# A change to a kernel

A Trainium2 kernel in raw Bass. Each change is traced through the code before it is run; then its result is given, and at the end why.

## The inputs

From the reference program:

~~~python
D_MODEL = 1024
BATCH = 1
SEQ = 256
DEPTH = 1
CHUNK = 64
Q_BLOCK = 128
DSA_HEADS = 8
DSA_HEAD_DIM = D_MODEL // DSA_HEADS
IDX_HEADS = 8
IDX_DIM = 64
IDX_TOPK_MAX = 256
GLA_HEADS = 4
GLA_DK = D_MODEL // 2 // GLA_HEADS
GLA_DV = D_MODEL // GLA_HEADS
GATE_RANK = 16
GATE_TAU = 16.0
N_EXPERTS = 32
TOP_K = 4
D_FF = D_MODEL
SWIGLU_LIMIT = 7.0
SWIGLU_ALPHA = 1.702
EXPERT_BLOCK = 128
EPS = 1e-6
IN_SIZES = (DSA_HEADS * DSA_HEAD_DIM, DSA_HEADS * DSA_HEAD_DIM, DSA_HEADS * DSA_HEAD_DIM,
            IDX_HEADS * IDX_DIM, IDX_DIM, IDX_HEADS,
            GLA_HEADS * GLA_DK, GLA_HEADS * GLA_DK, GLA_HEADS * GLA_DV, GLA_HEADS * GLA_DV,
            GATE_RANK, D_MODEL, D_MODEL)
IN_WIDTH = sum(IN_SIZES)
kernel_name = 'hybrid_dsa_gla_moe_adaln_block'
_drawn_inputs = setup_inputs
def setup_inputs(seed: int = 0) -> dict:
    key = jax.random.key(seed)
    ks = jax.random.split(key, 24)
    D = D_MODEL
    def nrm(k, shape, scale):
        return jax.random.normal(k, shape, jnp.float32) * scale
    return {
        'x': nrm(ks[0], (BATCH, SEQ, D), 1.0),
        'c': nrm(ks[1], (BATCH, D), 1.0),
        'w_ada': nrm(ks[2], (DEPTH, D, 6 * D), D ** -0.5),
        'b_ada': nrm(ks[3], (DEPTH, 6 * D), 0.02),
        'norm1_g': 1.0 + nrm(ks[4], (DEPTH, D), 0.02),
        'w_in': nrm(ks[5], (DEPTH, D, IN_WIDTH), D ** -0.5),
        'w_gate_lr': nrm(ks[6], (DEPTH, GATE_RANK, GLA_HEADS * GLA_DK), GATE_RANK ** -0.5),
        'b_gate': nrm(ks[7], (DEPTH, GLA_HEADS * GLA_DK), 0.1),
        'gla_norm_g': 1.0 + nrm(ks[8], (DEPTH, GLA_DV), 0.02),
        'w_branch_a': nrm(ks[9], (DEPTH, DSA_HEADS * DSA_HEAD_DIM, D), (DSA_HEADS * DSA_HEAD_DIM) ** -0.5),
        'w_branch_b': nrm(ks[10], (DEPTH, GLA_HEADS * GLA_DV, D), (GLA_HEADS * GLA_DV) ** -0.5),
        'w_out': nrm(ks[11], (DEPTH, D, D), D ** -0.5),
        'norm2_g': 1.0 + nrm(ks[12], (DEPTH, D), 0.02),
        'router_w': nrm(ks[13], (DEPTH, D, N_EXPERTS), D ** -0.5),
        'router_b': nrm(ks[14], (DEPTH, N_EXPERTS), 0.01),
        'w_gate_up': nrm(ks[15], (DEPTH, N_EXPERTS, D, 2 * D_FF), D ** -0.5),
        'b_gate_up': nrm(ks[16], (DEPTH, N_EXPERTS, 2 * D_FF), 0.02),
        'w_down': nrm(ks[17], (DEPTH, N_EXPERTS, D_FF, D), D_FF ** -0.5),
        'b_down': nrm(ks[18], (DEPTH, N_EXPERTS, D), 0.02),
        'final_g': 1.0 + nrm(ks[19], (D,), 0.02),
    }
def setup_inputs(seed=0):
    import zlib
    import numpy as np
    out = dict(_drawn_inputs(seed))
    spreads = {}
    factors = {'gla_norm_g': 3.889,
     'b_gate_up': 6.732,
     'b_down': 8.0,
     'final_g': 7.897,
     'router_b': 3.764}
    for name, (base, spread) in spreads.items():
        noise = np.random.default_rng([zlib.crc32(name.encode()), seed]).standard_normal(out[name].shape)
        drawn = base * np.exp(spread * noise) if base else spread * noise
        out[name] = __import__('jax').numpy.asarray(drawn.astype(out[name].dtype))
    for name, factor in factors.items():
        out[name] = (out[name] * factor).astype(out[name].dtype)
    return out
~~~

## The kernel

This version passes the check below. Parts that the changes do not touch are left out, as marked.

~~~python
import itertools
import math
from contextlib import ExitStack
import concourse.bass as bass
from concourse import mybir
F32 = mybir.dt.float32
I32 = mybir.dt.int32
BF16 = mybir.dt.bfloat16
ALU = mybir.AluOpType
ACT = mybir.ActivationFunctionType
AX = mybir.AxisListType
ds = bass.ds
P = 128
CHUNK = 64
EPS = 1e-6
IDX_DIM = 64
GATE_TAU = 16.0
TOP_K = 4
LIMIT = 7.0
ALPHA = 1.702
GATE_MOST = LIMIT / (1.0 + math.exp(-ALPHA * LIMIT))
HIDDEN = -1.0e30
GONE = -3.0e38
PAD = -2.0e38
SLOTS = 64
PLAN = (
# ... lines 27 to 44 left out
NUMBER = {name: n for n, (name, _) in enumerate(PLAN)}
TAKER = dict(PLAN)
FIRST = ["ada0", "ada1", "ada2", "colA", "xT0", "xT2", "ada3", "colB", "xT1", "xT3"]
TAKEN = [(name, TAKER[name]) for name in FIRST] + PLAN[10:]
OUT_COUNT = {name: 1 + sum(1 for _, w in TAKEN[:n] if w == who) for n, (name, who) in enumerate(TAKEN)}
PIECES = (
# ... lines 51 to 58 left out
PIECE_NO = {(kind, c): n for n, (kind, c, _) in enumerate(PIECES)}
def hybrid_block(nc, x, c, w_ada, b_ada, norm1_g, w_in, w_gate_lr, b_gate, gla_norm_g, w_branch_a, w_branch_b, w_out,
                 norm2_g, router_w, router_b, w_gate_up, b_gate_up, w_down, b_down, final_g, out):
    _, T, D = x.shape
    TT, KT = T // P, D // P
    H = D // P
    IH = 8
    GH = 4
    DV = D // GH
    NCH = T // CHUNK
    RANK = w_gate_lr.shape[1]
    E = w_gate_up.shape[1]
    MAXB = E + T * TOP_K // SLOTS
# ... lines 72 to 74 left out
    col, at = {}, 0
# ... lines 76 to 78 left out
    def columns(w, a, n):
        return w[0, :, a:a + n].rearrange("(k p) n -> p k n", p=P)
    def piece_source(kind, i):
        w = {"ada": w_ada, "wa": w_branch_a, "wb": w_branch_b, "wo": w_out}.get(kind, w_in)
        return columns(w, col.get(kind, 0) + 512 * i, 512)
    x2_store = nc.dram_tensor("x2_store", [T, D], F32, kind="Internal").ap()
    with ExitStack() as ctx:
        KB = 1024
        base = 16512
        def sb(name, at_kb, shape, dt=F32):
            return nc.alloc_sbuf_tensor_at(name, shape, dt, offset=base + int(at_kb * KB))
        def sem(name):
            return ctx.enter_context(nc.semaphore(name))
# ... lines 92 to 97 left out
        G = sb("G", 72, [P, GH * T])
        qe = sb("qe", 76, [P, GH, T])
        ke = sb("ke", 80, [P, GH, T])
        kd = sb("kd", 84, [P, GH, T])
        kdt = sb("kdt", 88, [P, TT, GH * P])
        S = [None, sb("S1", 72, [P, GH * DV]), sb("S2", 84, [P, GH * DV]), sb("S3", 92, [P, GH * DV])]
        z = sb("z", 84, [P, GH * T])
        wiT = sb("wiT", 88, [IH, T])
        softp = sb("softp", 88, [P, GH * T])
        reset = sb("reset", 92, [P, GH * T])
        AT = sb("AT", 96, [P, 512])
        qiT = sb("qiT", 98, [P, IH // 2, T])
# ... lines 110 to 114 left out
        qaT = sb("qaT", 120, [P, H, T])
        gaT = sb("gaT", 120, [P, KT, T])
        junk = sb("junk", 120, [P, D])
        kaT = sb("kaT", 128, [P, H, T])
        gmT = sb("gmT", 128, [P, KT, T])
        va = sb("va", 136, [P, TT, D])
        mergedT = sb("mergedT", 136, [P, KT, T])
        yb = sb("yb", 144, [P, TT, D])
        bgu = sb("bgu", 144, [3 * E, 2 * D])
        xn = sb("xn", 152, [P, TT, D])
        rel = [sb(f"rel{i}", 152 + 2 * i, [P, 512]) for i in range(2)]
        ojunk = sb("ojunk", 166, [P, DV])
        yaT = sb("yaT", 152, [P, H, T])
        ybT = sb("ybT", 160, [P, KT, T])
        h2T = sb("h2T", 160, [P, KT, T])
        wgl = sb("wgl", 160, [RANK, GH * P])
        wsm = sb("wsm", 162, [P, KT, P])
        lrT = sb("lrT", 167, [RANK, T])
        prob = [sb(f"prob{i}", 168 + 2 * i, [P, 512]) for i in range(4)]
        probT = [sb(f"probT{i}", 176 + 2 * i, [P, 512]) for i in range(4)]
        gt1 = sb("gt1", 168, [P, D])
        sc2g = sb("sc2g", 172, [P, D])
        sh2 = sb("sh2", 176, [P, D])
        gt2 = sb("gt2", 180, [P, D])
        score = [sb("score0", 184, [P, P]), sb("score1", 184.5, [P, T])]
        work = [[sb("work00", 185.5, [P, P]), sb("work01", 186, [P, P])],
                [sb("work10", 186.5, [P, T]), sb("work11", 187.5, [P, T])]]
        keep = [sb("keep0", 188.5, [P, P]), sb("keep1", 189, [P, T])]
        modq = [sb(f"modq{i}", 184 + 2 * i, [P, 512]) for i in range(2)]
        tmp = sb("tmp", 188, [P, 512])
        fgb = sb("fgb", 190, [P, D])
        ident = sb("ident", 194, [P, P])
        ones = sb("ones", 194.5, [P, P])
        inv32 = sb("inv32", 195, [P, P])
        stack = sb("stack", 197.0, [P, 32])
        before = sb("before", 195.5, [P, P])
        silc = sb("silc", 196, [P, KT, 32])
        gng = sb("gng", 200.75, [P, DV])
        wr = sb("wr", 201.75, [P, KT, E])
        rb = sb("rb", 202.75, [1, E])
        m_at = [203.0]
        def small(name, shape, dt=F32):
            n = 1
            for s in shape[1:]:
                n *= s
            t = sb(name, m_at[0], shape, dt)
            m_at[0] += (n * 4 + 31) // 32 * 32 / KB
            assert base + m_at[0] * KB <= 229368
            return t
        params = small("params", [P, 4 * KT + GH])
        ccol, bcol = params[:, 0:KT], params[:, KT:3 * KT]
        g1, bg = params[:, 3 * KT:4 * KT], params[:, 4 * KT:4 * KT + GH]
        csig = small("csig", [P, KT])
        gain1 = small("gain1", [P, KT])
        shift1 = small("shift1", [P, KT])
        wis = small("wis", [P, TT, IH])
        gsum = small("gsum", [P, GH, NCH])
        decay = small("decay", [P, GH, NCH])
        top8 = [small(f"top8_{i}", [P, 8]) for i in range(2)]
        mx = small("mx", [P, 24])
# ... lines 175 to 253 left out
        bank = [ctx.enter_context(nc.psum_tensor(f"bank{i}", [P, 512], F32)) for i in range(8)]
# ... lines 255 to 257 left out
        tile_full = sem("tile_full")
        out_act = sem("out_act")
        out_dve = sem("out_dve")
        piece_in = [sem(f"piece_in{i}") for i in range(NP2)]
        x_in, wsm_in, wgl_in, late_in = (sem(n) for n in ("x_in", "wsm_in", "wgl_in", "late_in"))
# ... lines 263 to 302 left out
        def tile(name):
            return bank[NUMBER[name] % 8]
        def wait_tile(eng, name):
            eng.wait_ge(tile_full, NUMBER[name] + 1)
        def wait_read(eng, name):
            if name.startswith("sum"):
                eng.wait_ge(modq_ready, int(name[3:]) + 1)
            else:
                wait_tile(eng, name)
        def wait_out(eng, name):
            eng.wait_ge(out_act if TAKER[name] == "A" else out_dve, OUT_COUNT[name])
        class Steps:
            def __init__(self, eng, own):
                self.eng, self.own, self.count, self.last = eng, own, {}, None
            def __call__(self, ins, signal=None):
                signal = signal or self.own
                ins.then_inc(signal, 1)
                self.count[signal.name] = self.count.get(signal.name, 0) + 1
                self.last = (signal, self.count[signal.name])
            def settle(self):
                self.eng.wait_ge(*self.last)
        block = ctx.enter_context(nc.Block())
        @block.sync
        def _(sp):
            def load_expert_piece(e, j):
                if j < 8:
                    w = w_gate_up[0, e, (j // 2) * 2 * P:(j // 2 + 1) * 2 * P, :].rearrange("(p r) n -> p r n", r=2)
                    sp.dma_start(gu_slot[j][:], w[:, j % 2, :]).then_inc(gu_in[j], 16)
                else:
                    i = j - 8
                    w = w_down[0, e, (i // 2) * 4 * P:(i // 2 + 1) * 4 * P, :].rearrange("(p r) n -> p r n", r=4)
                    sp.dma_start(dn_slot[i][:], w[:, 2 * (i % 2):2 * (i % 2) + 2, :]).then_inc(dn_in[i], 16)
            def land(e, n):
                w, rows, r = ((w_gate_up, slice(n * 2 * P, (n + 1) * 2 * P), 2) if n < 4 else
                              (w_down, slice((n - 4) * 4 * P, (n - 3) * 4 * P), 4))
                src = w[0, e, rows, :] if isinstance(e, int) else w[0, ds(e, 1), rows, :].rearrange("a p n -> (a p) n")
                sp.dma_start(landing[n % 3][:].rearrange("p a n -> p (a n)"),
                             src.rearrange("(p r) n -> p (r n)", r=r)).then_inc(unit_landed[n], 16)
            for n, (kind, i, last) in enumerate(PIECES):
                if n >= NP2:
                    wait_read(sp, PIECES[n - NP2][2])
                sp.dma_start(piece[n % NP2][:], piece_source(kind, i)).then_inc(piece_in[n % NP2], 16)
                if n == 3:
                    sp.dma_start(wsm[:, :, 0:96], columns(w_in, col["ki"], 96)).then_inc(wsm_in, 16)
                    sp.dma_start(wsm[:, :, 96:P], columns(w_in, col["lr"], 32)).then_inc(wsm_in, 16)
                if n == 4:
                    sp.dma_start(wgl[:], w_gate_lr[0]).then_inc(wgl_in, 16)
                if n == 7:
                    sp.dma_start(gng[:], gla_norm_g[0:1, :].to_broadcast([P, DV])).then_inc(late_in, 16)
                    sp.dma_start(wr[:], router_w[0].rearrange("(k p) n -> p k n", p=P)).then_inc(late_in, 16)
                    sp.dma_start(rb[:], router_b[0:1, :]).then_inc(late_in, 16)
                if kind in ("wa", "wb"):
                    wait_tile(sp, "o3")
                    load_expert_piece(0, 8 + 2 * (kind == "wb") + i)
            for j in range(8):
                user = [last for n, (_, _, last) in enumerate(PIECES) if n % NP2 == j // 2][-1]
                wait_read(sp, user)
                load_expert_piece(0, j)
            second_unit_in_place = [gu_in[1], gu_in[3], gu_in[5], gu_in[7], dn_in[1], dn_in[3]]
            for t in range(TT):
                sp.wait_ge(x2_ready, 2 * t + 2)
                sp.dma_start(x2_store[t * P:(t + 1) * P, :], xs[:, t, :]).then_inc(x2_kept, 16)
# ... lines 365 to 369 left out
            def expert_at(place):
                return sp.value_load(table_x[0:1, place:place + 1] if isinstance(place, int) else table_x[0:1, ds(place, 1)], min_val=0, max_val=E - 1)
            def land_rest(place):
                expert = expert_at(place)
                for n in range(3, 6):
                    sp.wait_ge(second_unit_in_place[n - 3], 16 * place + 16)
                    land(expert, n)
# ... lines 377 to 393 left out
            for t in range(TT):
                for q in range(2):
                    cols_ = slice(512 * q, 512 * q + 512)
                    sp.wait_ge(scaled_dve if t else scaled_act, q + 1)
                    sp.dma_start(out[0, t * P:(t + 1) * P, cols_], final[:, t, cols_]).then_inc(stored, 16)
# ... lines 399 to 481 left out
        def _(act):
            step = Steps(act, act_step)
            A = nc.scalar.activation
            act.dma_start(param_rows[0:KT, :], c[0].rearrange("(k p) -> k p", p=P)).then_inc(param_in, 16)
            act.dma_start(param_rows[KT:3 * KT, :], b_ada[0, 0:2 * D].rearrange("(k p) -> k p", p=P)).then_inc(param_in, 16)
            act.dma_start(param_rows[3 * KT:4 * KT, :], norm1_g[0].rearrange("(k p) -> k p", p=P)).then_inc(param_in, 16)
            act.dma_start(param_rows[4 * KT:4 * KT + GH, :], b_gate[0].rearrange("(h p) -> h p", p=P)).then_inc(param_in, 16)
            act.dma_start(xs[:], x[0].rearrange("(t p) n -> p t n", p=P)).then_inc(x_in, 16)
            def take(name, *ops):
                wait_tile(act, name)
                for n, (o, i, f, kw) in enumerate(ops):
                    ins = A(o, i, f, **kw)
                    if n == len(ops) - 1:
                        step(ins, out_act)
                    else:
                        step(ins)
            act.wait_ge(param_full, 1)
            step(A(params[:], bank[7][:, 0:4 * KT + GH], ACT.Copy), param_out)
            step.settle()
            step(A(csig[:], ccol, ACT.Sigmoid), csig_ready)
            act.wait_ge(x_in, 16)
            for t in range(TT):
                step(A(xn[:, t, :], xs[:, t, :], ACT.Square, accum_out=sq[:, t:t + 1]), xss_ready)
            act.wait_ge(xvar_ready, 1)
            step(A(root[:, 0:TT], sqe[:, 0:TT], ACT.Sqrt), xroot_ready)
            for i in range(4):
                take(f"ada{i}", (modp[i][:], tile(f"ada{i}")[:], ACT.Copy, {}))
            act.wait_ge(gain1_ready, 1)
            take("xT1", *[(hT[:, k, 0:P], tile("xT1")[:, (k % 4) * P:(k % 4 + 1) * P], ACT.Identity,
                           dict(scale=gain1[:, k:k + 1], bias=shift1[:, k:k + 1])) for k in range(4, 8)])
            take("small", (kiT[0:64, :], tile("small")[0:64, 0:T], ACT.Copy, {}),
                 (kiT[64:P, :], tile("small")[0:64, 0:T], ACT.Copy, {}),
                 (wiT[:], tile("small")[64:64 + IH, 0:T], ACT.Copy, dict(scale=float(IH) ** -0.5)),
                 (lrT[:], tile("small")[96:96 + RANK, 0:T], ACT.Copy, {}))
            for i in range(2):
                take(f"qi{i}", (qiT[:, 2 * i:2 * i + 2, :].rearrange("p a b -> p (a b)"), tile(f"qi{i}")[:], ACT.Copy,
                                dict(scale=IDX_DIM ** -0.5)))
            take("wi", (wis[:].rearrange("p t h -> p (t h)"), tile("wi")[:, 0:TT * IH], ACT.Copy, {}))
            for i in range(2):
                take(f"z{i}", *[(z[:, (2 * i + j) * T:(2 * i + j + 1) * T], tile(f"z{i}")[:, j * T:(j + 1) * T], ACT.Identity,
                                 dict(bias=bg[:, 2 * i + j:2 * i + j + 1])) for j in range(2)])
            step.settle()
            step(A(softp[:], z[:], ACT.Abs))
            step.settle()
            step(A(softp[:], softp[:], ACT.Exp, scale=-1.0))
            step.settle()
            step(A(softp[:], softp[:], ACT.Ln, bias=1.0), softp_ready)
            def take_qk(dst, kind, i):
                take(f"{kind}{i}", (dst[:, 2 * i:2 * i + 2, :].rearrange("p a b -> p (a b)"), tile(f"{kind}{i}")[:], ACT.Copy, {}))
            def take_rows(dst, kind, i):
                cc, t = divmod(i, TT)
                take(f"{kind}{i}", (dst[:, t, 512 * cc:512 * cc + 512], tile(f"{kind}{i}")[:], ACT.Copy, {}))
            take_qk(qaT, "qa", 0)
            take_qk(qaT, "qa", 1)
# ... lines 536 to 550 left out
            for t in range(TT):
                take(f"kdT{t}", (kdt[:, t, :], tile(f"kdT{t}")[:], ACT.Copy, {}))
            take("AT", (AT[:], tile("AT")[:], ACT.Copy, {}))
            take_qk(kaT, "ka", 2)
            take_qk(kaT, "ka", 3)
# ... lines 556 to 559 left out
            def exps(g):
                n, w = (4, P) if g < 2 else (2, 2 * P)
                act.wait_ge(nmx_ready, g + 1)
                for j in range(n):
                    ins = A(prob[g % 4][:, j * w:(j + 1) * w], prob[g % 4][:, j * w:(j + 1) * w], ACT.Exp,
                            bias=nmx[:, 4 * g + j:4 * g + j + 1], accum_out=esum[:, 4 * g + j:4 * g + j + 1])
                    step(ins, exp_ready if j == n - 1 else None)
            def gate_sig(i):
                cc, t = divmod(i, TT)
                wait_tile(act, f"gb{i}")
                step(A(yb[:, t, 512 * cc:512 * cc + 512], tile(f"gb{i}")[:], ACT.Sigmoid), gsig_ready)
            def take_probT(g):
                if g >= 4:
                    wait_tile(act, f"ya{g - 4}")
                take(f"pt{g}", (probT[g % 4][:], tile(f"pt{g}")[:], ACT.Copy, {}))
            def take_ya(i):
                t, half = divmod(i, 2)
                take(f"ya{i}", (yaT[:, 4 * half:4 * half + 4, t * P:(t + 1) * P],
                                tile(f"ya{i}")[:].rearrange("p (h q) -> p h q", h=4), ACT.Copy, {}))
# ... lines 579 to 604 left out
            def take_sig(dst, kind, i):
                take(f"{kind}{i}", (dst[:, 2 * i:2 * i + 2, :].rearrange("p a b -> p (a b)"), tile(f"{kind}{i}")[:], ACT.Sigmoid, {}))
            def take_T(dst, kind, i):
                t, half = divmod(i, 2)
                take(f"{kind}{i}", (dst[:, 4 * half:4 * half + 4, t * P:(t + 1) * P],
                                    tile(f"{kind}{i}")[:].rearrange("p (h q) -> p h q", h=4), ACT.Copy, {}))
# ... lines 611 to 621 left out
            def square_sum(t, cc):
                act.wait_ge(x2_ready, 2 * t + cc + 1)
                step.settle()
                step(A(junk[:, 0:512], xs[:, t, 512 * cc:512 * cc + 512], ACT.Square, accum_out=sq[:, 2 * cc + t:2 * cc + t + 1]),
                     x2ss_ready)
            def norm_root(t):
                act.wait_ge(x2var_ready, t + 1)
                step(A(root[:, t:t + 1], sqe[:, t:t + 1], ACT.Sqrt), x2root_ready)
            def take_partial(t):
                take(f"rp{t}", (rpart[:, t * P:(t + 1) * P], tile(f"rp{t}")[:, 0:P], ACT.Copy, {}))
# ... lines 632 to 657 left out
            act.wait_ge(wt_full, 1)
            A(wT[:], x_bank[:, 0:P], ACT.Copy).then_inc(wt_out, 1)
            act.wait_ge(tables_ready, 1)
            act.wait_ge(part_ready, 3 * TT)
            nb = act.value_load(table_n, min_val=E, max_val=MAXB)
            def act_block(g1_, g2_):
                act.wait_ge(gu_full, g1_)
                A(sig[:], gu_bank[0][:], ACT.Sigmoid, scale=ALPHA).then_inc(sig_ready, 1)
                if g2_ is not None:
                    act.wait_ge(gath_full, g2_)
                    A(gx[:], x_bank[:], ACT.Copy).then_inc(gx_out, 1)
                act.wait_ge(actT_full, g1_)
                A(actT[:].rearrange("p c s -> p (c s)"), a_bank[:], ACT.Copy).then_inc(actT_out, 1)
                if g2_ is not None:
                    act.wait_ge(gxT_full, g2_)
                    A(xg[:].rearrange("p j s -> p (j s)"), x_bank[:], ACT.Copy).then_inc(xg_out, 1)
                act.wait_ge(selwT_full, g1_)
                A(slot_w3[:], gu_bank[0][:, T:T + 3], ACT.Copy, accum_out=slot_w[:])
                act.wait_ge(sc_full, g1_)
                A((selT if g2_ is not None else selwT)[:], gu_bank[0][:, 0:T], ACT.Copy).then_inc(selw_out, 1)
                if g2_ is not None:
                    for i in range(3):
                        act.wait_ge(yrest_ready[i], g1_)
                        A(ypart[i][:], a_bank[:], ACT.Copy).then_inc(ypart_ready[i], 1)
            with act.Fori(0, act.snap(nb - 1)) as g:
                act_block(act.snap(g + 1), act.snap(g + 2))
# ... lines 684 to 698 left out
        def _(dve):
            V = nc.vector
            step = Steps(dve, dve_step)
            def chain(ins, signal=None):
                step(ins, signal)
                step.settle()
            def inverse_root(n, count, seen, var_ready, root_ready, first=0, done=None):
                c_ = slice(first, first + n)
                dve.wait_ge(*seen)
                chain(V.tensor_scalar(sqe[:, c_], sq[:, c_], 1.0 / count, EPS, ALU.mult, ALU.add), var_ready)
                dve.wait_ge(root_ready, 1 if n > 1 else first + 1)
                chain(V.reciprocal(rt_a[:, c_], root[:, c_]))
                chain(V.tensor_tensor(rt_b[:, c_], rt_a[:, c_], rt_a[:, c_], ALU.mult))
                chain(V.tensor_tensor(rt_b[:, c_], rt_b[:, c_], sqe[:, c_], ALU.mult))
                chain(V.tensor_scalar(rt_b[:, c_], rt_b[:, c_], -0.5, 1.5, ALU.mult, ALU.add))
                chain(V.tensor_tensor(rs[:, c_], rt_a[:, c_], rt_b[:, c_], ALU.mult), done)
# ... lines 715 to 725 left out
            def take_xT(i):
                t, half = divmod(i, 2)
                wait_tile(dve, f"xT{i}")
                for j in range(4):
                    k = 4 * half + j
                    step(V.tensor_scalar(hT[:, k, t * P:(t + 1) * P], tile(f"xT{i}")[:, j * P:(j + 1) * P],
                                         gain1[:, k:k + 1], shift1[:, k:k + 1], ALU.mult, ALU.add), out_dve if j == 3 else None)
            take_xT(0)
            take_xT(2)
            wait_tile(dve, "colB")
            chain(V.tensor_tensor(gain1[:, 4:8], tile("colB")[:, 0:4], bcol[:, KT + 4:2 * KT], ALU.add), out_dve)
            chain(V.tensor_tensor(gain1[:, 4:8], gain1[:, 4:8], g1[:, 4:8], ALU.mult), gain1_ready)
# ... lines 738 to 805 left out
            def logits(g):
# ... lines 807 to 813 left out
                L = prob[g % 4][:].rearrange("p (h s) -> p h s", h=n)
# ... lines 815 to 818 left out
            def normalize(g):
                n, w = (4, P) if g < 2 else (2, T)
                dve.wait_ge(exp_ready, g + 1)
                chain(V.reciprocal(erec[:, 4 * g:4 * g + n], esum[:, 4 * g:4 * g + n]))
                for j in range(n):
                    step(V.tensor_scalar(prob[g % 4][:, j * w:(j + 1) * w], prob[g % 4][:, j * w:(j + 1) * w],
                                         erec[:, 4 * g + j:4 * g + j + 1], None, ALU.mult), prob_ready if j == n - 1 else None)
            def gate(i):
                cc, t = divmod(i, TT)
                dst = yb[:, t, 512 * cc:512 * cc + 512]
                dve.wait_ge(gsig_ready, i + 1)
                chain(V.tensor_tensor(dst, tile(f"gb{i}")[:], dst, ALU.mult), out_dve)
                dst = dst.rearrange("p (h v) -> p h v", h=2)
                step(V.tensor_tensor(dst, dst, gng[:].unsqueeze(1).to_broadcast([P, 2, DV]), ALU.mult))
# ... lines 833 to 860 left out
            def take_sum(r):
                cols_ = slice(512 * (r % 2), 512 * (r % 2) + 512)
                dst = (gt1, sh2, sc2g, gt2)[r // 2][:, cols_]
                wait_tile(dve, f"ab{r}")
                if r // 2 == 2:
                    chain(V.tensor_tensor(dst, tile(f"ab{r}")[:], dst, ALU.mult))
                    step(V.tensor_tensor(dst, dst, fgb[:, cols_], ALU.add), out_dve)
                else:
                    step(V.tensor_tensor(dst, tile(f"ab{r}")[:], dst, ALU.add), out_dve)
            def take_wa(i):
                wait_tile(dve, f"wa{i}")
                wait_out(dve, f"ga{i}")
                step(V.tensor_tensor(mergedT[:, 2 * i:2 * i + 2, :].rearrange("p a b -> p (a b)"), tile(f"wa{i}")[:],
                                     gaT[:, 2 * i:2 * i + 2, :].rearrange("p a b -> p (a b)"), ALU.mult), out_dve)
            def take_wb(i):
                m = mergedT[:, 2 * i:2 * i + 2, :].rearrange("p a b -> p (a b)")
                wait_tile(dve, f"wb{i}")
                chain(V.tensor_tensor(tmp[:], tile(f"wb{i}")[:], gmT[:, 2 * i:2 * i + 2, :].rearrange("p a b -> p (a b)"),
                                      ALU.mult), out_dve)
                chain(V.tensor_tensor(m, m, tmp[:], ALU.add), merged_ready)
            def take_wo(i):
                cc, t = divmod(i, TT)
                xv = xs[:, t, 512 * cc:512 * cc + 512]
                wait_tile(dve, f"wo{i}")
                chain(V.tensor_tensor(tmp[:], tile(f"wo{i}")[:], gt1[:, 512 * cc:512 * cc + 512], ALU.mult), out_dve)
                chain(V.tensor_tensor(xv, xv, tmp[:], ALU.add), x2_ready)
                cols_ = slice(512 * cc, 512 * cc + 512)
                step(V.tensor_tensor(h2[:, t, cols_], xv, sc2g[:, cols_], ALU.mult))
            def second_norm(t):
                dve.wait_ge(x2ss_ready, 2 * t + 2)
                chain(V.tensor_tensor(sq[:, t:t + 1], sq[:, t:t + 1], sq[:, TT + t:TT + t + 1], ALU.add))
                inverse_root(1, D, (x2ss_ready, 2 * t + 2), x2var_ready, x2root_ready, first=t)
                for half in range(2):
                    cols_ = slice(512 * half, 512 * half + 512)
                    step(V.scalar_tensor_tensor(h2[:, t, cols_], h2[:, t, cols_], rs[:, t:t + 1], sh2[:, cols_],
                                                ALU.mult, ALU.add), h2_ready)
            def weigh(r):
                n = PIECE_NO["ada", 4 + r]
                w, dst = piece[n % NP2], modq[r % 2]
                dve.wait_ge(piece_in[n % NP2], 16 * (n // NP2 + 1))
                if r >= 2:
                    wait_tile(dve, f"ab{r - 2}")
                chain(V.tensor_scalar(dst[:], w[:, 0, :], csig[:, 0:1], None, ALU.mult))
                for k in range(1, KT):
                    chain(V.scalar_tensor_tensor(dst[:], w[:, k, :], csig[:, k:k + 1], dst[:], ALU.mult, ALU.add),
                          modq_ready if k == KT - 1 else None)
# ... lines 907 to 1007 left out
            def select(e):
                for t in range(TT):
                    ins = V.tensor_scalar(pick[:, t, :], iota[:], slot_id[:, t, ds(e, 1)], None, ALU.is_equal)
                ins.then_inc(sel_ready, 1)
            def select_weights(e):
                for t in range(TT):
                    slot = slot0[:, t:t + 1] if e is None else slot_id[:, t, ds(e, 1)]
                    V.tensor_scalar(chosen2[:, t, :, :], iota[:].unsqueeze(1).to_broadcast([P, 2, SLOTS]), slot, None, ALU.is_equal)
                one = (wpart[:, 0:1, :] if e is None else wpart[:, ds(e, 1), :]).rearrange("p a b -> p (a b)")
                V.tensor_copy(wtcol[:], one).then_inc(selw_ready, 1)
# ... lines 1018 to 1026 left out
            def subtract_part(i):
                for t in range(TT):
                    if i:
                        dve.wait_ge(part_ready, 2 * TT)
                        dve.wait_ge(left_ready, TT)
                        step(V.tensor_tensor(part[2][:, t, :], left[:, t, :], part[1][:, t, :], ALU.subtract), part_ready)
                    else:
                        dve.wait_ge(part_ready, t + 1)
                        step(V.tensor_tensor(left[:, t, :], h2[:, t, :], part[0][:, t, :], ALU.subtract), left_ready)
# ... lines 1036 to 1045 left out
            def activation(g1_):
                dve.wait_ge(gu_full, g1_)
                V.tensor_scalar(gu_bank[1][:], gu_bank[1][:], LIMIT + 1.0, 1.0 - LIMIT, ALU.min, ALU.max).then_inc(ucl_ready, 1)
                dve.wait_ge(sig_ready, g1_)
                V.scalar_tensor_tensor(gcl[:], gu_bank[0][:], LIMIT, sig[:], ALU.min, ALU.mult).then_inc(gs_ready, 1)
                dve.wait_ge(gs_ready, g1_)
                dve.wait_ge(ucl_ready, g1_)
                V.scalar_tensor_tensor(act_t[:], gcl[:], GATE_MOST, gu_bank[1][:], ALU.min, ALU.mult).then_inc(act_ready, 1)
            def scale_y(into, after, signal):
                dve.wait_ge(y_full, after)
                dve.wait_ge(selw_out, after)
                V.scalar_tensor_tensor(into[:], a_bank[:], slot_w[:], gt2q[:], ALU.mult, ALU.mult).then_inc(signal, 1)
            with dve.Fori(0, dve.snap(nb - 1)) as g:
                g1_ = dve.snap(g + 1)
# ... lines 1060 to 1066 left out
                dve.wait_ge(selwT_full, g1_)
                V.tensor_scalar(esel[:], ones[0:3 * E, 0:SLOTS], of_block[:, ds(g + 1, 1)], None, ALU.mult).then_inc(esel_ready, 1)
                select_weights(e)
                scale_y(a_bank, dve.snap(g + 2), yrest_ready[0])
# ... lines 1071 to 1077 left out
            for t in range(TT):
                dve.wait_ge(last_full, t + 1)
                for q in range(2):
                    cols_ = slice(512 * q, 512 * q + 512)
                    step(V.tensor_tensor(xs[:, t, cols_], sum_bank[t][q][:], xs[:, t, cols_], ALU.add), add_done)
            dve.wait_ge(fg_in, 16)
# ... lines 1084 to 1088 left out
            for q in range(2):
                cols_ = slice(512 * q, 512 * q + 512)
                step(V.scalar_tensor_tensor(final[:, 1, cols_], xs[:, 1, cols_], rs[:, 1:2], fgl[:, cols_], ALU.mult, ALU.mult),
                     scaled_dve)
        @block.tensor
        def _(pe):
            M = nc.tensor.matmul
            filled = [0]
            def keep_busy(into, n):
                for _ in range(n):
                    M(into[:], bias3[:, 0:P], bias3[:, 0:512], start=True, stop=True)
            def begin(name):
                assert PLAN[filled[0]][0] == name, (PLAN[filled[0]][0], name)
                if filled[0] >= 8:
                    wait_out(pe, PLAN[filled[0] - 8][0])
                filled[0] += 1
                return tile(name)
            def full(ins):
                ins.then_inc(tile_full, 1)
            def arrived(kind, c):
                n = PIECE_NO[kind, c]
                pe.wait_ge(piece_in[n % NP2], 16 * (n // NP2 + 1))
                return piece[n % NP2]
            def modulation_part(name, a):
                w = arrived("ada", a)
                ps = begin(name)
                for r in range(2):
                    for q in range(4):
                        k = 4 * r + q
                        ins = M(ps[32 * q:32 * q + 32, :], silc[:, k, :], w[:, k, :], start=(r == 0), stop=(r == 1),
                                tile_position=(0, 32 * q))
                full(ins)
            def by_feature(kind, c, src):
                w = arrived(kind, c)
                for j in range(2):
                    ps = begin(f"{kind}{2 * c + j}")
                    for f in range(2):
                        for k in range(KT):
                            a = (2 * j + f) * P
                            ins = M(ps[:, f * T:(f + 1) * T], w[:, k, a:a + P], src[:, k, :], start=(k == 0), stop=(k == KT - 1))
                    full(ins)
            def by_token(kind, c, src):
                w = arrived(kind, c)
                for t in range(TT):
                    ps = begin(f"{kind}{2 * c + t}")
                    for k in range(KT):
                        ins = M(ps[:], src[:, k, t * P:(t + 1) * P], w[:, k, :], start=(k == 0), stop=(k == KT - 1))
                    full(ins)
            def transposes(name, src, t, half):
                ps = begin(name)
                for j in range(4):
                    a = (4 * half + j) * P
                    ins = nc.tensor.transpose(ps[:, j * P:(j + 1) * P], src[:, t, a:a + P], ident[:])
                full(ins)
            pe.wait_ge(consts_ready, 1)
            pe.wait_ge(param_in, 64)
            nc.tensor.transpose(bank[7][:, 0:4 * KT + GH], param_rows[:], ident[0:4 * KT + GH, 0:4 * KT + GH]).then_inc(param_full, 1)
            pe.wait_ge(silc_ready, 1)
            def modulation_columns(ps, a, i):
                wait_out(pe, f"ada{i}")
                for f in range(4):
                    ins = M(ps[:, a + f:a + f + 1], modp[i][:, f * P:(f + 1) * P], inv32[:, 0:1], start=True, stop=True)
                return ins
            modulation_part("ada0", 0)
            modulation_part("ada1", 1)
            for i in range(4):
                t, half = divmod(i, 2)
                pe.wait_ge(xn_ready, t + 1)
                transposes(f"xT{i}", xn, t, half)
            modulation_part("ada2", 2)
            ps = begin("colA")
            for i in range(3):
                ins = modulation_columns(ps, 4 * i, i)
            full(ins)
            modulation_part("ada3", 3)
            full(modulation_columns(begin("colB"), 0, 3))
            pe.wait_ge(wsm_in, 32)
            ps = begin("small")
            for k in range(KT):
                if k == 0:
                    wait_out(pe, "xT2")
                elif k == 4:
                    wait_out(pe, "xT1")
                    wait_out(pe, "xT3")
                ins = M(ps[:, 0:T], wsm[:, k, :], hT[:, k, :], start=(k == 0), stop=(k == KT - 1))
            full(ins)
            by_feature("qi", 0, hT)
            wait_out(pe, "small")
            ps = begin("wi")
            for t in range(TT):
                ins = M(ps[:, t * IH:(t + 1) * IH], wiT[:, t * P:(t + 1) * P], ident[0:IH, 0:IH], start=True, stop=True)
            full(ins)
            pe.wait_ge(wgl_in, 16)
            for i in range(2):
                ps = begin(f"z{i}")
                for j in range(2):
                    h = 2 * i + j
                    ins = M(ps[:, j * T:(j + 1) * T], wgl[:, h * P:(h + 1) * P], lrT[:], start=True, stop=True)
                full(ins)
            by_feature("qa", 0, hT)
            wait_out(pe, "qi1")
            def index_products(t, names, heads):
                w = P if t == 0 else T
                banks_ = []
                for name in names:
                    banks_.append(begin(name))
                for j in range(len(heads[0])):
                    for b_ in range(2):
                        h = heads[b_][j]
                        r = 64 * (h % 2)
                        ins = M(banks_[b_][:, j * w:(j + 1) * w], qiT[r:r + 64, h // 2, t * P:(t + 1) * P], kiT[r:r + 64, 0:w],
                                start=True, stop=True)
                        if j == len(heads[0]) - 1:
                            full(ins)
            index_products(0, ("sx0", "sx1"), ((0, 2, 4, 6), (1, 3, 5, 7)))
            index_products(1, ("sy0", "sy1"), ((0, 2), (1, 3)))
# ... lines 1205 to 1209 left out
            for t in range(TT):
                ps = begin(f"kdT{t}")
                pe.wait_ge(kd_ready, 2)
                for h in range(GH):
                    ins = nc.tensor.transpose(ps[:, h * P:(h + 1) * P], kd[:, h, t * P:(t + 1) * P], ident[:])
                full(ins)
            ps = begin("AT")
            wait_out(pe, "kb1")
            for m, h in itertools.product(range(NCH // 2), range(GH)):
                for n in (2 * m, 2 * m + 1):
                    r = 64 * (n % 2)
                    a = (h * 2 + n // 2) * CHUNK
                    ins = M(ps[r:r + 64, a:a + CHUNK], ke[:, h, n * CHUNK:(n + 1) * CHUNK], qe[:, h, n * CHUNK:(n + 1) * CHUNK],
                            start=True, stop=True)
            full(ins)
            by_feature("ka", 1, hT)
            by_token("vb", 0, hT)
            by_token("vb", 1, hT)
            def state_half(n, half):
                cn = n - 1
                r, t = 64 * (cn % 2), cn // 2
                ps = tile(f"s{n}{'ab'[half]}")
                for j in range(2):
                    h = 2 * half + j
                    yield M(ps[:, j * DV:(j + 1) * DV], kdt[r:r + 64, t, h * P:(h + 1) * P], vb[r:r + 64, t, h * DV:(h + 1) * DV],
                            start=True, stop=True)
# ... lines 1236 to 1250 left out
            def logit_products(g):
                ps = begin(f"lg{g}")
                if g < 2:
                    t, w, heads = 0, P, range(4 * g, 4 * g + 4)
                else:
                    t, w, heads = 1, T, range(2 * (g - 2), 2 * (g - 2) + 2)
                for j, h in enumerate(heads):
                    ins = M(ps[:, j * w:(j + 1) * w], qaT[:, h, t * P:(t + 1) * P], kaT[:, h, 0:w], start=True, stop=True)
                full(ins)
            def prob_transposes(g):
                ps = begin(f"pt{g}")
                pe.wait_ge(prob_ready, g + 1)
                for j in range(4):
                    ins = nc.tensor.transpose(ps[:, j * P:(j + 1) * P], prob[g % 4][:, j * P:(j + 1) * P], ident[:])
                full(ins)
            def attend(i):
                ps = begin(f"ya{i}")
                t, half = divmod(i, 2)
                if t == 0:
                    wait_out(pe, f"pt{i}")
                    for j in range(4):
                        h = 4 * half + j
                        ins = M(ps[:, j * P:(j + 1) * P], va[:, 0, h * P:(h + 1) * P], probT[i][:, j * P:(j + 1) * P],
                                start=True, stop=True)
                else:
                    wait_out(pe, f"pt{3 + 2 * half}")
                    for j in range(4):
                        h = 4 * half + j
                        g = 2 + h // 2
                        for s_ in range(TT):
                            a = ((h % 2) * 2 + s_) * P
                            ins = M(ps[:, j * P:(j + 1) * P], va[:, s_, h * P:(h + 1) * P], probT[g % 4][:, a:a + P],
                                    start=(s_ == 0), stop=(s_ == TT - 1))
                full(ins)
            wait_out(pe, "va3")
            logit_products(0)
# ... lines 1287 to 1296 left out
            by_token("gb", 1, hT)
            for g in range(2, 6):
                prob_transposes(g)
            pe.wait_ge(at_masked, 2)
            wait_out(pe, "s3b")
            for i in range(4):
                t, half = divmod(i, 2)
                ps = begin(f"o{i}")
                for j in range(2):
                    h = 2 * half + j
                    vcols = slice(h * DV, (h + 1) * DV)
                    for n in (2 * t, 2 * t + 1):
                        r = 64 * (n % 2)
                        a = (h * 2 + n // 2) * CHUNK
                        ins = M(ps[r:r + 64, j * DV:(j + 1) * DV], AT[r:r + 64, a:a + CHUNK], vb[r:r + 64, t, vcols],
                                start=True, stop=(n == 0))
                    for n in (2 * t, 2 * t + 1):
                        r = 64 * (n % 2)
                        if n > 0:
                            ins = M(ps[r:r + 64, j * DV:(j + 1) * DV], qe[:, h, n * CHUNK:(n + 1) * CHUNK], S[n][:, vcols],
                                    start=False, stop=True)
                full(ins)
            attend(2)
            attend(3)
            def add_parts(r):
                ps = begin(f"ab{r}")
                pe.wait_ge(modq_ready, r + 1)
                full(M(ps[:], ones[:], modq[r % 2][:], start=True, stop=True))
            by_feature("ga", 0, hT)
            by_feature("ga", 1, hT)
            add_parts(0)
            for i in range(4):
                t, half = divmod(i, 2)
                wait_out(pe, f"o{2 * t + 1}")
                transposes(f"yT{i}", yb, t, half)
            r = 2
# ... lines 1333 to 1338 left out
            for t in range(TT):
                for c in range(2):
                    w = arrived("wo", c)
                    ps = begin(f"wo{2 * c + t}")
                    for k in range(KT):
                        ins = M(ps[:], mergedT[:, k, t * P:(t + 1) * P], w[:, k, :], start=(k == 0), stop=(k == KT - 1))
                    full(ins)
                if t == 0:
                    add_parts(7)
            pe.wait_ge(late_in, 48)
            pe.wait_ge(bias3_ready, 1)
            for t in range(TT):
                for half in range(2):
                    pe.wait_ge(h2_ready, 2 * t + half + 1)
                    transposes(f"hh{2 * t + half}", h2, t, half)
                ps = begin(f"rp{t}")
                keep_busy(ps, 3 if t else 7)
                for r in range(2):
                    wait_out(pe, f"hh{2 * t + r}")
                    for q in range(4):
                        k = 4 * r + q
                        ins = M(ps[32 * q:32 * q + 32, 0:P], wr[:, k, :], h2T[:, k, t * P:(t + 1) * P], start=(r == 0), stop=(r == 1))
                full(ins)
                ps = begin(f"rl{t}")
                M(ps[:, 0:E], ones[0:1, :], rb[:], start=True, stop=False)
                wait_out(pe, f"rp{t}")
                full(M(ps[:, 0:E], rpart[:, t * P:(t + 1) * P], stack[:], start=False, stop=True))
# ... lines 1366 to 1376 left out
            full(ins)
            def gather(into):
                for t in range(TT):
                    for q in range(2):
                        ins = M(into[64 * q:64 * q + 64, :], sel[:, t, :], h2[:, t, 512 * q:512 * q + 512],
                                start=(t == 0), stop=(t == TT - 1))
                ins.then_inc(gath_full, 1)
            def gather_transposes(into):
                for j in range(4):
                    ins = nc.tensor.transpose(into[:, j * P:(j + 1) * P],
                                              gx[:].rearrange("p (m i r) -> p m r i", m=2, r=2)[:, j // 2, j % 2, :], ident[:])
                ins.then_inc(gxT_full, 1)
# ... lines 1389 to 1401 left out
            def block_tables():
                ps = begin("te")
                pe.wait_ge(places_ready, 1)
                for (a, b), which, rows in zip(zip(ends, ends[1:]), (expert_no, place16, expert_no, first1, blocks_col),
                                               (of_block, of_block, by_place, by_place, ones)):
                    M(ps[0:1, a:b], which[0:E, :], rows[0:E, 0:b - a], start=True, stop=True)
                full(M(ps[:, 256:256 + E], first_w[:], ident[0:E, 0:E], start=True, stop=True))
            def weight_transposes():
                pe.wait_ge(wts_ready, TT)
                nc.tensor.transpose(x_bank[:, 0:P], wts4[:].rearrange("p t q e -> p (t q e)"), ident[:]).then_inc(wt_full, 1)
            def scatter(t):
                for i in range(3):
                    for q in range(2):
                        ins = M(sum_bank[t][q][:], selT[64 * q:64 * q + 64, t * P:(t + 1) * P], ypart[i][64 * q:64 * q + 64, :],
                                start=False, stop=False)
                return ins
            def scatter_last(t):
                for q in range(2):
                    ins = M(sum_bank[t][q][:], selwT[64 * q:64 * q + 64, t * P:(t + 1) * P], ysb[64 * q:64 * q + 64, :],
                            start=False, stop=True)
                return ins
            def bias_rows():
                for i in range(4):
                    t, q = divmod(i, 2)
                    M(sum_bank[t][q][:], wT[E * i:E * (i + 1), :], bd[E * i:E * (i + 1), 512 * q:512 * q + 512], start=False, stop=False,
                      tile_position=(E * i, 0))
# ... lines 1428 to 1446 left out
            def next_rows(g2_):
                pe.wait_ge(sel_ready, g2_)
                sources = [(t, i) for t in range(TT) for i in range(3)]
                for t, i in sources:
                    for q in range(2):
                        ins = M(x_bank[64 * q:64 * q + 64, :], pick[:, t, :], part[i][:, t, 512 * q:512 * q + 512],
                                start=(t == 0 and i == 0), stop=(t == TT - 1 and i == 2))
                        if t == 0 and i == 0 and q == 0:
                            ins.then_inc(gu_used[KT - 1], 1)
                ins.then_inc(gath_full, 1)
# ... lines 1457 to 1509 left out
_INS = ['x', 'c', 'w_ada', 'b_ada', 'norm1_g', 'w_in', 'w_gate_lr', 'b_gate', 'gla_norm_g', 'w_branch_a', 'w_branch_b',
        'w_out', 'norm2_g', 'router_w', 'router_b', 'w_gate_up', 'b_gate_up', 'w_down', 'b_down', 'final_g']
def kernel(**inputs):
# ... lines 1513 to 1517 left out
    for name in _INS:
        a = np.ascontiguousarray(inputs[name])
        arrays[f"in_{name}"] = a
        args.append(nc.dram_tensor(f"in_{name}", a.shape, mybir.dt.from_np(a.dtype), kind="ExternalInput").ap())
    out = nc.dram_tensor("out_0", inputs['x'].shape, F32, kind="ExternalOutput").ap()
# ... lines 1523 to 1526 left out
~~~

## The check

Each version is built for the chip and then run in the instruction-level simulator with its race detector on. The run must end, and the outputs must be finite and agree with the reference within bounds. A version can fail by a data race, a semaphore race, a deadlock, NaN or inf, wrong values, a read of memory that it has not written, or a refusal by the build. The simulator fills memory that was never written with NaN and refuses most reads of bytes that still belong to an earlier tile.

## Change 1, to the kernel above

~~~diff
--- before.py
+++ after.py
@@ -127,9 +127,9 @@
         yaT = sb("yaT", 152, [P, H, T])
         ybT = sb("ybT", 160, [P, KT, T])
         h2T = sb("h2T", 160, [P, KT, T])
-        wgl = sb("wgl", 160, [RANK, GH * P])
+        wgl = sb("wgl", 160, [P, P])
         wsm = sb("wsm", 162, [P, KT, P])
-        lrT = sb("lrT", 167, [RANK, T])
+        lrT = sb("lrT", 167, [P, T])
         prob = [sb(f"prob{i}", 168 + 2 * i, [P, 512]) for i in range(4)]
         probT = [sb(f"probT{i}", 176 + 2 * i, [P, 512]) for i in range(4)]
         gt1 = sb("gt1", 168, [P, D])
@@ -346,7 +346,8 @@
                     sp.dma_start(wsm[:, :, 0:96], columns(w_in, col["ki"], 96)).then_inc(wsm_in, 16)
                     sp.dma_start(wsm[:, :, 96:P], columns(w_in, col["lr"], 32)).then_inc(wsm_in, 16)
                 if n == 4:
-                    sp.dma_start(wgl[:], w_gate_lr[0]).then_inc(wgl_in, 16)
+                    for h in range(GH):
+                        sp.dma_start(wgl[32 * h:32 * h + RANK, :], w_gate_lr[0, :, h * P:(h + 1) * P]).then_inc(wgl_in, 16)
                 if n == 7:
                     sp.dma_start(gng[:], gla_norm_g[0:1, :].to_broadcast([P, DV])).then_inc(late_in, 16)
                     sp.dma_start(wr[:], router_w[0].rearrange("(k p) n -> p k n", p=P)).then_inc(late_in, 16)
@@ -512,7 +513,7 @@
             take("small", (kiT[0:64, :], tile("small")[0:64, 0:T], ACT.Copy, {}),
                  (kiT[64:P, :], tile("small")[0:64, 0:T], ACT.Copy, {}),
                  (wiT[:], tile("small")[64:64 + IH, 0:T], ACT.Copy, dict(scale=float(IH) ** -0.5)),
-                 (lrT[:], tile("small")[96:96 + RANK, 0:T], ACT.Copy, {}))
+                 *[(lrT[32 * h:32 * h + RANK, :], tile("small")[96:96 + RANK, 0:T], ACT.Copy, {}) for h in range(GH)])
             for i in range(2):
                 take(f"qi{i}", (qiT[:, 2 * i:2 * i + 2, :].rearrange("p a b -> p (a b)"), tile(f"qi{i}")[:], ACT.Copy,
                                 dict(scale=IDX_DIM ** -0.5)))
@@ -1109,9 +1110,13 @@
                 n = PIECE_NO[kind, c]
                 pe.wait_ge(piece_in[n % NP2], 16 * (n // NP2 + 1))
                 return piece[n % NP2]
-            def modulation_part(name, a):
+            def warm_up(into, n):
+                for _ in range(n):
+                    M(into[:], ones[:], reset[:, 0:512], start=True, stop=True)
+            def modulation_part(name, a, fillers):
+                ps = begin(name)
+                warm_up(ps, fillers)
                 w = arrived("ada", a)
-                ps = begin(name)
                 for r in range(2):
                     for q in range(4):
                         k = 4 * r + q
@@ -1143,25 +1148,28 @@
             pe.wait_ge(consts_ready, 1)
             pe.wait_ge(param_in, 64)
             nc.tensor.transpose(bank[7][:, 0:4 * KT + GH], param_rows[:], ident[0:4 * KT + GH, 0:4 * KT + GH]).then_inc(param_full, 1)
+            warm_up(bank[0], 2)
             pe.wait_ge(silc_ready, 1)
             def modulation_columns(ps, a, i):
                 wait_out(pe, f"ada{i}")
                 for f in range(4):
                     ins = M(ps[:, a + f:a + f + 1], modp[i][:, f * P:(f + 1) * P], inv32[:, 0:1], start=True, stop=True)
                 return ins
-            modulation_part("ada0", 0)
-            modulation_part("ada1", 1)
+            modulation_part("ada0", 0, 0)
+            modulation_part("ada1", 1, 3)
             for i in range(4):
                 t, half = divmod(i, 2)
                 pe.wait_ge(xn_ready, t + 1)
                 transposes(f"xT{i}", xn, t, half)
-            modulation_part("ada2", 2)
+            modulation_part("ada2", 2, 2)
             ps = begin("colA")
             for i in range(3):
                 ins = modulation_columns(ps, 4 * i, i)
             full(ins)
-            modulation_part("ada3", 3)
-            full(modulation_columns(begin("colB"), 0, 3))
+            modulation_part("ada3", 3, 2)
+            ps = begin("colB")
+            warm_up(ps, 1)
+            full(modulation_columns(ps, 0, 3))
             pe.wait_ge(wsm_in, 32)
             ps = begin("small")
             for k in range(KT):
@@ -1178,13 +1186,14 @@
             for t in range(TT):
                 ins = M(ps[:, t * IH:(t + 1) * IH], wiT[:, t * P:(t + 1) * P], ident[0:IH, 0:IH], start=True, stop=True)
             full(ins)
-            pe.wait_ge(wgl_in, 16)
-            for i in range(2):
-                ps = begin(f"z{i}")
-                for j in range(2):
-                    h = 2 * i + j
-                    ins = M(ps[:, j * T:(j + 1) * T], wgl[:, h * P:(h + 1) * P], lrT[:], start=True, stop=True)
-                full(ins)
+            pe.wait_ge(wgl_in, 16 * GH)
+            z_banks = [begin(f"z{i}") for i in range(2)]
+            for h in (0, 2, 1, 3):
+                i, j = divmod(h, 2)
+                ins = M(z_banks[i][:, j * T:(j + 1) * T], wgl[32 * h:32 * h + RANK, :], lrT[32 * h:32 * h + RANK, :], start=True,
+                        stop=True, tile_position=(32 * h, 0))
+                if j == 1:
+                    full(ins)
             by_feature("qa", 0, hT)
             wait_out(pe, "qi1")
             def index_products(t, names, heads):
@@ -1310,6 +1319,9 @@
                         a = (h * 2 + n // 2) * CHUNK
                         ins = M(ps[r:r + 64, j * DV:(j + 1) * DV], AT[r:r + 64, a:a + CHUNK], vb[r:r + 64, t, vcols],
                                 start=True, stop=(n == 0))
+                for j in range(2):
+                    h = 2 * half + j
+                    vcols = slice(h * DV, (h + 1) * DV)
                     for n in (2 * t, 2 * t + 1):
                         r = 64 * (n % 2)
                         if n > 0:
~~~

### Trace

**Step 1. The hunks, in order.**
- Hunk 1: `wgl` becomes `[P, P]` at 160 KB; `lrT` becomes `[P, T]` at 167 KB.
- Hunk 2: four DMAs fill `wgl[32h:32h+16, :]`, each adding 16 to `wgl_in`.
- Hunk 3: the `"small"` take writes `lrT` four times, at partitions 0, 32, 64 and 96.
- Hunk 4: new `warm_up` reads `ones` and `reset[:, 0:512]`; `modulation_part` calls `begin` before `arrived`.
- Hunk 5: two fillers go into `bank[0]`; ada1, ada2, ada3 and colB get 3, 2, 2 and 1.
- Hunk 6: z0 and z1 are begun together; heads run 0, 2, 1, 3 at `tile_position=(32 * h, 0)`; the wait becomes `16 * GH`.
- Hunk 7: in the `o` tiles, the `AT` products of both `j` come before the `qe` products of either.

**Step 2. Do the new layouts overlap a live buffer?** `wgl` takes 128 × 4 = 512 B per partition, 160 to 160.5 KB, where it had 2 KB on 16 partitions. `xn` is 2 × 1024 × 4 = 8 KB from 152, so it ends at 160. `lrT` is 1 KB, 167 to 168. `wsm` covers 162 to 166, `ojunk` 166 to 167, and `prob0` starts at 168. `ybT` and `h2T` also cover 160 to 168, but belong to later phases: the `yT` transposes come after z in PE order. The printed layout has no new overlap.

**Step 3. Does the DMA count match?** The loop issues four DMAs, so `wgl_in` ends at 4 × 16 = 64, and `pe.wait_ge(wgl_in, 16 * GH)` asks for 64. Only the full total releases PE, so no intermediate value is trusted. Source `[16, 128]` matches destination `[16, 128]`. Partitions 16–31 of each group stay unwritten, and the matmul slice `32 * h:32 * h + RANK` never names them.

**Step 4. Is `lrT` complete before z reads it?** The copies start at 0, 32, 64, 96 from tile partitions 96–111. Only h=3 raises `out_act`; the earlier ones raise the own step semaphore, counted dynamically by `Steps`. ScalarE's queue is strict FIFO, and `wait_out(pe, "small")` before `wi` precedes z. The last copy carries the signal, just as `kiT` and `wiT` lie ahead of it. One `out_act` increment per take is retained, so `OUT_COUNT` still holds.

**Step 5. Who writes `reset` before the first filler?** PE waits `consts_ready` and `param_in` first. The writer of `reset` is in the omitted lines, so whether `consts_ready` covers it stays open and carries no verdict.

**Step 6. Do fillers damage their banks?** The calls fix the PLAN order as ada0=0, ada1=1, xT0..3=2..5, ada2=6, colA=7, ada3=8, colB=9. The fillers before ada0 use bank 0, while ScalarE reads bank 7 for `params`. ada3 reuses bank 0 after `begin` waits for ada0's out; colB reuses bank 1 after ada1's out. Then ada3's r=0 matmuls use `start=True` on all four quadrants, so filler data is overwritten. In colB each column write has `start=True`, and the reader takes only columns 0:4. `full` is raised only on the real last matmul. These banks are sound.

**Step 7. Can `begin` before `arrived` deadlock?** ada3 waits for ada0's take, which ScalarE does after tile ada0, already issued. The same two waits existed in the other order, and the piece DMA does not depend on ada3's `begin`. No cycle appears here.

**Step 8. Do z0 and z1 get banks and signals in order?** small=10, qi0=11, qi1=12, wi=13, z0=14, z1=15. z0 is bank 6 and waits for ada2; z1 is bank 7 and waits for colA. Neither out depends on z0. h=1 raises `full` for z0, then h=3 for z1, so `tile_full` becomes 15, then 16. Matmuls complete in program order, so h=0 is finished by h=1's signal.

**Step 9. May two row tiles write z0's bank?** h=0 uses rows 0–31 and writes `z_banks[0][:, 0:256]`. h=2 uses rows 64–95 and bank 7. h=1 uses rows 32–63 and writes columns 256:512 of bank 6. No wait stands between them, and h=2 occupies neither row group. The Trainium skill's PSUM page says that TensorE writes from different row tiles into one bank × quadrant collide when simultaneous, even at disjoint columns, and its TensorE page gives starts about 4 ns apart for such tiles. The interleaving 0, 2, 1, 3 separates them by one issue, not by completion. The same applies to h=2 and h=3 in bank 7. This is a genuine hazard. By contrast, `index_products` gives each 64-row group its own bank. Whether the detector counts same-queue matmuls as unordered cannot be settled from these lines.

**Step 10. What does the regrouping of `o` do to the written bits?** Take i=0: t=0, half=0, n in (0, 1), DV=256, so j=0 is columns 0:256 and j=1 is columns 256:512 of one 2 KiB bank.
- j=0, n=0, r=0: `start=True`, stop; bits of columns 0:256 set in quadrants 0, 1.
- j=0, n=1, r=64: `start=True`; columns 0:256 set in quadrants 2, 3.
- j=1, n=0: `start=True` clears the whole bank's bits in quadrants 0, 1, then sets 256:512.
- j=1, n=1: the same in quadrants 2, 3. Columns 0:256 keep data but lose their bits.
- Second loop, j=0, n=1: `start=False` into columns 0:256 of quadrants 2, 3. The bits are clear, so `qe`·`S[1]` overwrites the `AT`·`vb` result.
- j=1, n=1: its bits are set, so it adds correctly.

The PSUM page of the Trainium skill states this rule: a `first_mm` clears bits across the bank on the touched quadrants, and a following write without it replaces data where the bit is clear.

**Step 11. Was the former order safe, and how far does it reach?** Formerly j=0 received both its `AT` and `qe` products before j=1's `start=True`; clearing bits of a finished sum is harmless. Now the middle tile i=2 (t=1, half=0, n=2, 3) loses the `AT` term of head 0 in both chunks, and i=3 loses head 2's in both. i=1 loses head 2's in chunk 1. Only chunk 0 escapes, because n=0 has no `qe` product. So heads 0 and 2 lack their intra-chunk attention for 192 of 256 tokens. Everything remains finite.

**Step 12. Does something downstream hide it?** The `o` results reach `yb`, are transposed as `yT`, and feed branch b, the merge, `x2` and the router. Half the heads lose a principal term, and routing may shift too. A tolerance is unlikely to absorb that.

**Step 13. Weighing.** The bank-wide bit clearing in `o` is certain on every schedule and gives finite wrong output. The row-tile collision in z comes earlier in the program but depends on overlap and on how the detector treats one queue. `reset` stays unseen. The expected failure is wrong values from the `o` tiles, with a bank conflict at z0/z1 as the alternative.

Verdict before the run: it gives wrong values (chance of passing: 3 in 100).

### Result

The version failed with a data race.

~~~text
PsumBankConflict: PSUM bank conflict (core 0): PE WRITE(bank6) and the earlier PE WRITE(bank6) both use PSUM bank 6, partitions 0-31, and nothing orders them: the earlier instruction is PE instruction #118 and engine PE is only synchronized with PE instructions through #83. PSUM collision: two Tensor Engine matmuls from different row tiles (stationary operands at SBUF partitions 0 and 32, tiling mode 32x128) write the same PSUM bank quadrant (partitions 0-127 and 0-127) without ordering. The PE array runs different row tiles of one tiling mode concurrently; on trn2 this is NRT error 1004 (PSUM_COLLISION) at 4 or more fp32 columns per matmul and silently wrong sums at 1-2 columns.
Prior Instruction I-1978 :  PE Matmult wait:S[out_dve]>=1 out=[dt.float32@bank6_set:[[512, 128], [1, 256]]] in=[dt.float32@lrT_108_set:[[256, 16], [1, 256]], dt.float32@wgl_106_set:[[128, 16], [1, 128]]] start_tensor_calc=True stop_tensor_calc=True tile_size=(32, 128) tile_position=(0, 0) 
Current Instruction I-1980 :  PE Matmult out=[dt.float32@bank6_set+256:[[512, 128], [1, 256]]] in=[dt.float32@lrT_108_set+8192:[[256, 16], [1, 256]], dt.float32@wgl_106_set+4096:[[128, 16], [1, 128]]] start_tensor_calc=True stop_tensor_calc=True tile_size=(32, 128) tile_position=(32, 0)  update:S[tile_full]++1
~~~

## Trying a fix

Step 9 found it: I-1978 is h=0, row tile 0; I-1980 is h=1, row tile 32, both into bank6. PE is synchronized only through #83, before #118. Each z bank needs one row tile; bank 7 likewise. Step 10's `start=True` in `o` also needs mending.

~~~diff
--- before.py
+++ after.py
@@ -128,5 +128,5 @@
         ybT = sb("ybT", 160, [P, KT, T])
         h2T = sb("h2T", 160, [P, KT, T])
-        wgl = sb("wgl", 160, [P, P])
+        wgl = sb("wgl", 160, [P, 2 * P])
         wsm = sb("wsm", 162, [P, KT, P])
         lrT = sb("lrT", 167, [P, T])
@@ -348,5 +348,6 @@
                 if n == 4:
                     for h in range(GH):
-                        sp.dma_start(wgl[32 * h:32 * h + RANK, :], w_gate_lr[0, :, h * P:(h + 1) * P]).then_inc(wgl_in, 16)
+                        r, a = 64 * (h // 2), (h % 2) * P
+                        sp.dma_start(wgl[r:r + RANK, a:a + P], w_gate_lr[0, :, h * P:(h + 1) * P]).then_inc(wgl_in, 16)
                 if n == 7:
                     sp.dma_start(gng[:], gla_norm_g[0:1, :].to_broadcast([P, DV])).then_inc(late_in, 16)
@@ -514,5 +515,5 @@
                  (kiT[64:P, :], tile("small")[0:64, 0:T], ACT.Copy, {}),
                  (wiT[:], tile("small")[64:64 + IH, 0:T], ACT.Copy, dict(scale=float(IH) ** -0.5)),
-                 *[(lrT[32 * h:32 * h + RANK, :], tile("small")[96:96 + RANK, 0:T], ACT.Copy, {}) for h in range(GH)])
+                 *[(lrT[64 * i:64 * i + RANK, :], tile("small")[96:96 + RANK, 0:T], ACT.Copy, {}) for i in range(2)])
             for i in range(2):
                 take(f"qi{i}", (qiT[:, 2 * i:2 * i + 2, :].rearrange("p a b -> p (a b)"), tile(f"qi{i}")[:], ACT.Copy,
@@ -1191,6 +1192,7 @@
             for h in (0, 2, 1, 3):
                 i, j = divmod(h, 2)
-                ins = M(z_banks[i][:, j * T:(j + 1) * T], wgl[32 * h:32 * h + RANK, :], lrT[32 * h:32 * h + RANK, :], start=True,
-                        stop=True, tile_position=(32 * h, 0))
+                r = 64 * i
+                ins = M(z_banks[i][:, j * T:(j + 1) * T], wgl[r:r + RANK, j * P:(j + 1) * P], lrT[r:r + RANK, :], start=True,
+                        stop=True, tile_position=(r, 0))
                 if j == 1:
                     full(ins)
@@ -1319,5 +1321,5 @@
                         a = (h * 2 + n // 2) * CHUNK
                         ins = M(ps[r:r + 64, j * DV:(j + 1) * DV], AT[r:r + 64, a:a + CHUNK], vb[r:r + 64, t, vcols],
-                                start=True, stop=(n == 0))
+                                start=(j == 0), stop=(n == 0))
                 for j in range(2):
                     h = 2 * half + j
~~~

Bank 6 now sees only row tile 0 and bank 7 only row tile 64, so queue order suffices within each. `wgl` grows to 1 KB, inside its former 2 KB, and `wgl_in` still reaches 64. In `o`, only j=0 clears the bits; j=1's `AT` products find them clear and overwrite, and every `qe` product adds. Remaining risks are unseen users of the widened partitions and how the simulator treats a first write with `start=False`; both look small. Chance of passing: 85 in 100.

The patched version stopped with an error in the simulator.

~~~text
RuntimeError: I-2452: start=False matmul into bank5 outside an open accumulation group in that PSUM bank (none started, already stopped, or the data belongs to another group): missing start=True?
~~~

### A second try, on top of the first

The z conflict no longer shows; the first try fell short in `o`. I-2452 is a `start=False` matmul into bank5 with no open accumulation group that it belongs to. The message names no tile; likely it is an `o` tile. For i=0, the j=0, n=0 product carries `stop=True`, and then j=1, n=0 begins columns 256:512 with `start=False`. That is the line the first patch altered to `start=(j == 0)`. Putting back `start=True` alone would return step 10's loss: j=1 clears the bits of columns 0:256 before j=0's `qe` product is added. One cure is for each head to open with `start=True` and finish its sum before the next head opens. Removing the second `for j` header and putting back `start=True` supplies both, and the rest of the change stays.

~~~diff
--- before.py
+++ after.py
@@ -1321,8 +1321,5 @@
                         a = (h * 2 + n // 2) * CHUNK
                         ins = M(ps[r:r + 64, j * DV:(j + 1) * DV], AT[r:r + 64, a:a + CHUNK], vb[r:r + 64, t, vcols],
-                                start=(j == 0), stop=(n == 0))
-                for j in range(2):
-                    h = 2 * half + j
-                    vcols = slice(h * DV, (h + 1) * DV)
+                                start=True, stop=(n == 0))
                     for n in (2 * t, 2 * t + 1):
                         r = 64 * (n % 2)
~~~

The `o` loop is again the order of the passing version: both `AT` products of a head, its `qe` products, then the next head's `start=True`, which clears only the bits of finished sums. The fillers and the two concurrent z row tiles remain. What is left is whether the new z layout and fillers give right values to the end; the first try passed z without a message, so the risk is small. Chance of passing: 93 in 100.

The patched version passed the check.

The check passes; its simulator reports neither the z conflict nor I-2452 (the patched version was not run on a chip). In z this is a cure without added waits: one row tile per bank. It gives up four row tiles for two, and the whole regrouping of `o`. The link from I-2452 to an `o` tile was inference, though the pass bears it out. No run tested the filler hunks alone.

## Why change 1 failed

What decides z is the rule in the message and in the Trainium skill's PSUM page: different row tiles of one tiling mode may run at once and must not write one bank × quadrant unordered, disjoint columns included. Before the change no `tile_position` was given and all four z products read `wgl` and `lrT` from partition 0, hence from one row tile, for which queue order is enough.

The regrouped `o` tiles held a second fault. By the skill's bit rule, a `start=True` clears the bits of the whole bank on its quadrants, so a sum must be finished before another head's `start=True` there. The simulator's check asks more of these products: a `start=False` product here has to belong to an accumulation group that is still open. The former loop met both, since each head opened and finished before the next.

A chip would be harmed by the z products: the skill records error 1004 at 4 or more fp32 columns, and these matmuls write 256.

The trace in hindsight. Step 9 found the exact pair and called it "a genuine hazard", then left open "Whether the detector counts same-queue matmuls as unordered". Step 13 ranked it as the alternative, behind the bits. The check fails a version for a data race, and no wait stands between h=0 and h=1. With z issued long before `o`, a conflict stops the run before any output is compared, so it should have been forecast ahead of the wrong values. Step 9's phrase "separates them by one issue, not by completion" should have decided the forecast.

Steps 10 and 11 stand by the skill's bit rule. No run compared outputs with that fault in place: the first stopped at z, and the first try, which had altered the `start` flags, was refused at I-2452. Step 12's estimate therefore stays untested. Step 13's forecast of wrong values also passed over the simulator's rule on groups: in the order of change 1, j=1 opens its own sum in the same bank quadrants while the sum of j=0 is still open, so the run would probably have been refused in `o` before any values were compared. The first try's `start=(j == 0)` followed the bit rule but not the simulator's rule on open groups; the patched version satisfies both.

Step 5's open question on `reset` is answered for the simulator: the patched version passes with the fillers in place.

To carry over. When small-K matmuls are moved to different row tiles, list the PSUM bank and quadrants of each, and treat two row tiles of one tiling mode in one bank quadrant with no wait or explicit drain between them as a conflict, even at disjoint columns on the one TensorE queue. A conflict there is met before a later numeric fault. When several sums share a bank quadrant, finish each before the next one's `start=True` there.
